# A change to a kernel

A Trainium2 kernel in Tile. Each change is traced through the code before it is run; then its result is given, and at the end why.

## The inputs

From the reference program:

~~~python
D_MODEL = 1024
BATCH = 1
SEQ = 1024
DEPTH = 2
GRID_W = 64
CTX_LEN = 256
HEAD_DIM = 64
GLA_HEADS = 4
NA_HEADS = 6
SWA_HEADS = 6
SWA_KV_HEADS = 2
GLA_W = GLA_HEADS * HEAD_DIM
NA_W = NA_HEADS * HEAD_DIM
SWA_W = SWA_HEADS * HEAD_DIM
SWA_KV_W = SWA_KV_HEADS * HEAD_DIM
MIX_WIDTH = GLA_W + NA_W + SWA_W
GLA_RANK = 16
GLA_TAU = 16.0
GLA_CHUNK = 64
NA_KH = 8
NA_KW = 16
NA_QW = 16
NA_CB = NA_KW + NA_QW
SWA_WINDOW = 128
SWA_BLOCK = 128
ROPE_THETA = 10000.0
NORM_EPS = 1e-6
D_FF = -(-8 * D_MODEL // (3 * 256)) * 256
IN_SPLITS = (GLA_W, GLA_W, GLA_W, GLA_W, GLA_RANK, GLA_RANK, NA_W, NA_W, NA_W, SWA_W, SWA_KV_W, SWA_KV_W)
IN_WIDTH = sum(IN_SPLITS)
kernel_name = 'hybrid_parallel_head_groups_dit'
_drawn_inputs = setup_inputs
def setup_inputs(seed: int = 0) -> dict:
    key = jax.random.key(seed)
    ks = jax.random.split(key, 24)
    f32 = jnp.float32
    D = D_MODEL
    def nrm(k, shape, s):
        return jax.random.normal(k, shape, f32) * s
    return {
        'x': nrm(ks[0], (BATCH, SEQ, D), 1.0),
        'c': nrm(ks[1], (BATCH, D), 1.0),
        'ctx': nrm(ks[2], (BATCH, CTX_LEN, D), 1.0),
        'c_ctx': nrm(ks[3], (D,), 1.0),
        'w_mod': nrm(ks[4], (DEPTH, D, 6 * D), 0.5 * D ** -0.5),
        'b_mod': nrm(ks[5], (DEPTH, 6 * D), 0.02),
        'norm_mix': 1.0 + nrm(ks[6], (DEPTH, D), 0.05),
        'norm_ffn': 1.0 + nrm(ks[7], (DEPTH, D), 0.05),
        'w_in': nrm(ks[8], (DEPTH, D, IN_WIDTH), D ** -0.5),
        'gla_wa2_f': nrm(ks[9], (DEPTH, GLA_RANK, GLA_W), GLA_RANK ** -0.5),
        'gla_ba_f': nrm(ks[10], (DEPTH, GLA_W), 0.5),
        'gla_wa2_b': nrm(ks[11], (DEPTH, GLA_RANK, GLA_W), GLA_RANK ** -0.5),
        'gla_ba_b': nrm(ks[12], (DEPTH, GLA_W), 0.5),
        'gla_norm': 1.0 + nrm(ks[13], (DEPTH, GLA_W), 0.05),
        'na_rpb': nrm(ks[14], (DEPTH, NA_HEADS, 2 * NA_KH - 1, 2 * NA_KW - 1), 0.1),
        'swa_sink': nrm(ks[15], (DEPTH, SWA_HEADS), 0.5),
        'w_out': nrm(ks[16], (DEPTH, MIX_WIDTH, D), MIX_WIDTH ** -0.5),
        'w_gate': nrm(ks[17], (DEPTH, D, D_FF), D ** -0.5),
        'w_up': nrm(ks[18], (DEPTH, D, D_FF), D ** -0.5),
        'w_down': nrm(ks[19], (DEPTH, D_FF, D), D_FF ** -0.5),
        'final_norm': 1.0 + nrm(ks[20], (D,), 0.05),
    }
def setup_inputs(seed=0):
    import zlib
    import numpy as np
    out = dict(_drawn_inputs(seed))
    spreads = {}
    factors = {'norm_mix': 3.772,
     'gla_wa2_f': 3.36,
     'gla_wa2_b': 3.295,
     'gla_norm': 7.884,
     'na_rpb': 8.0,
     'swa_sink': 8.0,
     'norm_ffn': 6.167}
    for name, (base, spread) in spreads.items():
        noise = np.random.default_rng([zlib.crc32(name.encode()), seed]).standard_normal(out[name].shape)
        drawn = base * np.exp(spread * noise) if base else spread * noise
        out[name] = jnp.asarray(drawn.astype(out[name].dtype))
    for name, factor in factors.items():
        out[name] = (out[name] * factor).astype(out[name].dtype)
    return out
~~~

## The kernel

This version passes the check below. Parts that the changes do not touch are left out, as marked.

~~~python
import math
from contextlib import ExitStack
import numpy as np
import concourse.bass as bass
import concourse.tile as tile
from concourse import mybir
from concourse.masks import make_identity
from concourse._compat import with_exitstack
F32 = mybir.dt.float32
F32R = mybir.dt.float32r
I32 = mybir.dt.int32
AF = mybir.ActivationFunctionType
# ... lines 13 to 17 left out
KD = 8
T = 1024
C = 256
N = T + C
DEPTH = 2
FF = 2816
NF = FF // 128
# ... lines 25 to 29 left out
def host_constants():
# ... lines 31 to 43 left out
    for half in range(2):
        for pi, (n, cs) in enumerate(((0, 0), (1, 8), (3, 32))):
            for r in range(8):
                rr = 8 * half + r
                r0 = min(max(rr - 4, 0), 8) - 4 * half
                for c in range(16):
                    cc = 16 * n + c
                    c0 = min(max(cc - 8, 0), 48) - cs
# ... lines 52 to 76 left out
def hybrid_layers(ctx: ExitStack, tc: tile.TileContext, A, K, out):
    nc = tc.nc
    V, S, G, PE, SY = nc.vector, nc.scalar, nc.gpsimd, nc.tensor, nc.sync
    cst = ctx.enter_context(tc.tile_pool(name="cst", bufs=1))
# ... lines 81 to 83 left out
    sm = ctx.enter_context(tc.tile_pool(name="sm", bufs=8))
    ps = ctx.enter_context(tc.tile_pool(name="ps", bufs=1, space=PSUM))
    dr = ctx.enter_context(tc.tile_pool(name="dr", bufs=1, space=DRAM))
    uid = [0]
    def nm(s):
        uid[0] += 1
        return f"{s}_{uid[0]}"
    def t_h(s, dt=F32R):
        return big.tile([128, N], dt, tag="h", name=nm(s), bufs=16)
    def t_s(s, dt=F32):
        return big.tile([128, N], dt, tag="s5", name=nm(s), bufs=9)
    def t_w2(s, shape=(128, 512), dt=F32):
        return wk.tile(list(shape), dt, tag="w2", name=nm(s), bufs=6)
    def t_ev(s):
        return wk.tile([128, 512], F32, tag="ev", name=nm(s), bufs=3)
    def t_rt(s):
        return wk.tile([128, 112], F32, tag="rt", name=nm(s), bufs=2)
    def t_p(s):
        return wk.tile([128, 640], F32, tag="p5", name=nm(s), bufs=4)
    def p_a(s):
        return ps.tile([128, 512], F32, tag="pa", name=nm(s), bufs=2)
    def p_b(s):
        return ps.tile([128, 512], F32, tag="pb", name=nm(s), bufs=3)
    def p_c(s):
        return ps.tile([128, 512], F32, tag="pc", name=nm(s), bufs=3)
# ... lines 109 to 112 left out
    def small(s, w=1):
        return sm.tile([128, w], F32, tag=f"s{w}", name=nm(s), bufs=7)
# ... lines 115 to 151 left out
    modT = [cst.tile([128, 2, 48], F32, name=f"modT{l}") for l in range(DEPTH)]
    av = [cst.tile([128, 2, 2, 8], F32, name=f"av{l}") for l in range(DEPTH)]
# ... lines 154 to 160 left out
    xmD = [dr.tile([128, T], F32, name=f"xmD{k}") for k in range(KD)]
    aD = [dr.tile([128, T], F32, name=f"aD{f}") for f in range(NF)]
# ... lines 163 to 171 left out
    def t_raw(name, shape, dt=F32):
        return wp.tile(shape, dt, tag="wr", name=nm(name), bufs=2)
    def run(gen):
        for _ in gen:
            pass
# ... lines 177 to 191 left out
    def split(raw, name, shape, engine=V):
# ... lines 193 to 197 left out
    def wcols(w, c0, engine=V):
# ... lines 199 to 201 left out
    def wtok(w, pieces, spare=()):
# ... lines 203 to 222 left out
    def modulation_first(l):
        acc = p_a("mod")
        for k in range(KD):
            ws = []
# ... lines 227 to 320 left out
    def square_sums(x, blks):
        ss = {}
        def add(k, blk):
# ... lines 324 to 335 left out
    def token_rstd(ss, n):
        pb = p_b("ssb")
# ... lines 338 to 342 left out
    def across(rq, n):
# ... lines 344 to 349 left out
        rs = t_w2("rs")
        S.activation(rs[:, :n], pr[:, :n], AF.Copy)
        return rs
    def modulate(l, which, x, rs, k, hh, hl, blk, pool):
        o, n = blk
        v = 1 if o == 1024 else 0
        a = av[l][:, which, v, k:k + 1]
        b = modT[l][:, v, 24 * which + k:24 * which + k + 1]
        hi, lo = hh[k][:, o:o + n], hl[k][:, o:o + n]
        t = t_ev("nt")[:, :n]
        if pool:
            G.tensor_tensor(t, x, rs, ALU.mult)
            S.activation(hi, t, AF.Identity, bias=b, scale=a)
            V.tensor_scalar(t, t, a, b, ALU.mult, ALU.add)
            V.tensor_tensor(lo, t, hi.bitcast(F32), ALU.subtract)
        else:
            V.scalar_tensor_tensor(t, x, a, rs, ALU.mult, ALU.mult)
            S.activation(hi, t, AF.Identity, bias=b)
            V.scalar_tensor_tensor(lo, t, b, hi.bitcast(F32), ALU.add, ALU.subtract)
    def block_rstd(ss, blk):
        rq = token_rstd(ss[blk[0]], blk[1])
        return lambda: across(rq, blk[1])
    def norm_block(l, which, x, rs, hh, hl, blk):
        o, n = blk
        for k in range(KD):
            modulate(l, which, x[k][:, o:o + n], rs[:, :n], k, hh, hl, blk, k % 2 == 1)
            yield
# ... lines 377 to 393 left out
        for d, (w2, b2) in enumerate((("gla_wa2_f", "gla_ba_f"), ("gla_wa2_b", "gla_ba_b"))):
# ... lines 395 to 422 left out
    def gla(l, hh, hl, ctx_out, before, given):
# ... lines 424 to 426 left out
        blks = (BC, B0, B1)
# ... lines 428 to 456 left out
        ws = wtok(w_in, ((512, 256), (1024, 32)))
# ... lines 458 to 500 left out
        def finish():
            fb = blks if ctx_out else blks[1:]
            pb = p_b("gms")
# ... lines 504 to 510 left out
            for p in range(2):
                c0, c1 = 20 * p, 20 * p + (20 if ctx_out else 16)
# ... lines 513 to 531 left out
    def gla_block(l, p, d, blk, visit, qT, kT, oT, vtile, st_in, full):
# ... lines 533 to 573 left out
        order = list(range(nch)) if d == 0 else list(range(nch - 1, -1, -1))
# ... lines 575 to 627 left out
    def store_parts(dst, src, o, n, scale, grid=False):
# ... lines 629 to 642 left out
    def swa_proj(l, hh, hl, ctx_out):
        w_in = A["w_in"][l]
        for g in range(2):
            ws = wtok(w_in, ((2208 + 192 * g, 192), (2592 + 64 * g, 64), (2720 + 64 * g, 64)), (2, 3) if g == 0 else ())
            for o, n in (BC, B0, B1):
                sts = []
                for j in range(n // 128):
                    t = o // 128 + j
                    pt = p_a("swp")
                    c0 = 0
                    if o == 1024 and not ctx_out:
                        c0 = 192
                    proj_tok(ws, hh, hl, t, pt[:, c0:320], c0, 320 - c0)
                    st = t_p("swst")
                    with tc.high_priority(600):
# ... lines 658 to 660 left out
                        if o < 1024:
# ... lines 662 to 670 left out
                            G.tensor_tensor(st[:, 0:256], st[:, 0:256], tm[:, 0:256], ALU.add)
                        else:
                            if c0:
                                G.memset(st[:, 128:192], 0.0)
                            V.tensor_copy(st[:, c0:256], pt[:, c0:256])
                    sts.append(st)
                    yield
                for i in range(1 if o == 1024 and not ctx_out else 0, 2):
                    tt = p_a("tab")
                    for j, st in enumerate(sts):
                        PE.transpose(tt[:, j * 128:(j + 1) * 128], st[:, 128 * i:128 * i + 128], ident)
                    with tc.high_priority(600):
                        store_parts(swD[l][2 * g + i], tt, o, n, qsc if i else -0.125)
    def nv_proj(l, hh, hl):
        w_in = A["w_in"][l]
        ws = wtok(w_in, ((1824, 384),), (3,))
        for t in range(10):
            pt = p_a("nvp")
            proj_tok(ws, hh, hl, t, pt, 0, 384)
            ev = t_ev("nvev")
            S.activation(ev[:, :384], pt[:, :384], AF.Copy)
            dst = vD[l][t * 128:(t + 1) * 128, :] if t < 8 else vcD[l][(t - 8) * 128:(t - 7) * 128, :]
            SY.dma_start(dst, ev[:, :384])
            yield
    def nqk_proj(l, hh, hl, ctx_out):
        w_in = A["w_in"][l]
        for p in range(3):
            for qk in range(2):
                w = wcols(w_in, 1056 + 384 * qk + 128 * p)
                for blk in (BC, B0, B1):
                    o, n = blk
                    if blk is BC and qk == 0 and not ctx_out:
                        continue
                    pt = p_a("nqk")
                    proj_T(w, hh, hl, blk, pt)
                    store_parts(naD[l][2 * p + qk], pt, o, n, 1.0 if qk else -0.125, qk == 0 and blk is not BC)
                    yield
# ... lines 708 to 718 left out
    def qk(dst, q, k, qs, ks):
        PE.matmul(dst, qs(q), ks(k[0]), start=True, stop=False)
        line[:] = [PE.matmul(dst, qs(q), ks(k[1]), start=False, stop=True)]
    def softmax_pair(nl, emit_loc, emit_ctx, bias, nsk, m, sums):
        sc = p_c("sc")
        pr = [t_p("P") if nsk is not None else wp.tile([128, 640], F32, tag="wx", name=nm("P"), bufs=8)
              for _ in range(2)]
# ... lines 726 to 728 left out
        for i in range(2 if nl else 0):
            sl.append(p_c("sl"))
            emit_loc(i, sl[i][:, 0:nl])
        for i in range(2):
            V.tensor_scalar(pr[i][:, nl:nl + 256], sc[:, i * 256:(i + 1) * 256], 1.0,
                            BIG if nsk is None else nsk[:, i:i + 1], ALU.mult, ALU.min, accum_out=m[:, i:i + 1])
            if nl:
                V.tensor_tensor_reduce(out=pr[i][:, 0:nl], in0=sl[i][:, 0:nl], in1=bias(i), scale=1.0,
                                       scalar=m[:, i:i + 1], op0=ALU.add, op1=ALU.min, accum_out=m[:, i:i + 1])
        for i in range(2):
            P = pr[i][:, 0:nl + 256]
            exps[:] = [S.activation(P, P, AF.Exp, bias=m[:, i:i + 1], scale=-1.0, accum_out=sums[:, i:i + 1])]
# ... lines 741 to 747 left out
    def turn_pair(pr, nck, banks):
        res = []
        for g, c in enumerate(range(0, nck, 2)):
            w = min(2, nck - c)
            tp = banks[g]("ptp")
            for cc in range(w):
                for i in range(2):
                    line[:] = [PE.transpose(tp[:, (cc * 2 + i) * 128:(cc * 2 + i + 1) * 128],
                                            pr[i][:, (c + cc) * 128:(c + cc + 1) * 128], ident)]
            pT = t_w2("pT")
# ... lines 758 to 761 left out
            res.append(pT)
        return res
    def pv_pair(pT, nck, vfun, op):
        for c in range(nck):
            for i in range(2):
                o = ((c % 2) * 2 + i) * 128
                line[:] = [PE.matmul(op[64 * i:64 * i + 64], vfun(i, c), pT[c // 2][:, o:o + 128],
                                     start=(c == 0), stop=(c == nck - 1), tile_position=(0, 64 * i))]
    def denominators(mins, sums, nt, nsk=None, grid=False):
        bc = t_w2("bc")
        n = 128 * nt
        rr = small("rr", 8)
        if nsk is not None:
            e = small("e", 8)
            V.tensor_tensor(e[:, :2 * nt].rearrange("p (j h) -> p j h", h=2),
                            mins[:, :2 * nt].rearrange("p (j h) -> p j h", h=2),
                            nsk.unsqueeze(1).to_broadcast([128, nt, 2]), ALU.subtract)
            S.activation(e[:, :2 * nt], e[:, :2 * nt], AF.Exp)
            V.tensor_tensor(sums[:, :2 * nt], sums[:, :2 * nt], e[:, :2 * nt], ALU.add)
        V.reciprocal(rr[:, :2 * nt], sums[:, :2 * nt])
        V.tensor_copy(bc[:, :n].rearrange("p (j c) -> p j c", c=64),
                      rr[:, :2 * nt].unsqueeze(2).to_broadcast([128, 2 * nt, 64]))
        rt = p_b("rrt")
        for j in range(nt):
            PE.transpose(rt[:, 128 * j:128 * j + 128], bc[:, 128 * j:128 * j + 128], ident)
        ys = t_w2("ys")
        dst, den = ys[:, :n], rt[:, :n]
        if grid:
            dst = dst.rearrange("p (r n c) -> p r n c", n=4, c=16)
            den = den.rearrange("p (n r c) -> p r n c", r=8, c=16)
        S.activation(dst, den, AF.Copy)
        return ys
    def normalised(ys, op, nt, grid=False):
        n = 128 * nt
        dst, num = ys[:, :n], op[:, :n]
        if grid:
            dst = dst.rearrange("p (r n c) -> p r n c", n=4, c=16)
            num = num.rearrange("p (n r c) -> p r n c", r=8, c=16)
        V.tensor_tensor(dst, dst, num, ALU.mult)
    def pipeline(tiles):
        late = []
        def step(scores=None):
            if scores is None or len(late) == 2:
                turns, values = late.pop(0)
# ... lines 806 to 811 left out
        for scores, turns, values in tiles:
            step(scores)
            late.append((turns, values))
            yield
        while late:
            step()
    def swa_mix(l, ctx_out):
        nn = N if ctx_out else T
        vsw = t_s("vsw")
        SY.dma_start(vsw.rearrange("p (t e) -> p t e", e=128), vswD[l].rearrange("(t p) e -> p t e", p=128))
        ks = [make_k(swD[l][2 * g + 1], 64, t_s) for g in range(2)]
        def tile(pair, qs, nsk, b, i, jt, nt, box):
            lo, hi = (max(i - 1, 0), min(i + 2, 8)) if i < 8 else (0, 0)
            m0 = 128 * (lo - i + 1) if i < 8 else 0
            cks = list(range(lo, hi)) + [8, 9]
            nl = 128 * (hi - lo)
            def qsl(x):
                return x[:, i * 128:(i + 1) * 128]
            def scores():
                if jt == 0:
                    box["m"], box["sums"] = small("m", 8), small("sums", 8)
                box[jt] = softmax_pair(
                    nl,
                    lambda a, dst: qk(dst, qs[a], ks[pair[a][0]], qsl, lambda x: x[:, lo * 128:hi * 128]),
                    lambda a, dst: qk(dst, qs[a], ks[pair[a][0]], qsl, lambda x: x[:, T:N]),
                    lambda a: swam[:, m0:m0 + nl], nsk,
                    box["m"][:, 2 * jt:2 * jt + 2], box["sums"][:, 2 * jt:2 * jt + 2])
            def vf(a, c):
                o = cks[c] * 128 + 64 * pair[a][0]
                return vsw[:, o:o + 64]
            def turns():
                box[jt] = turn_pair(box[jt], len(cks), (p_b, p_b, p_b))
                if jt == nt - 1:
                    box["ys"] = denominators(box["m"], box["sums"], nt, nsk)
            def values():
                if jt == 0:
                    box["op"] = p_b("swo")
                op = box["op"]
                pv_pair(box[jt], len(cks), vf, op[:, 128 * jt:128 * jt + 128])
                if jt == nt - 1:
                    ys = box["ys"]
                    normalised(ys, op, nt)
                    for a in range(2):
                        r0 = 640 + 64 * (3 * pair[a][0] + pair[a][1])
                        G.dma_start(yD[l][b][r0:r0 + 64, :], ys[64 * a:64 * a + 64, :128 * nt])
            return scores, turns, values
        def tiles():
            for pair in (((0, 0), (0, 1)), ((1, 0), (1, 1)), ((0, 2), (1, 2))):
                qs = [make_q(swD[l][2 * g + j // 2], 64 * (j % 2), nn, t_s) for g, j in pair]
                h0, h1 = [3 * g + j for g, j in pair]
                nsk = rev(nsink[l], h0, [[h1 - h0, 2]])
                for b, grp in enumerate(((0, 1, 2, 3), (4, 5, 6, 7), (8, 9))[:3 if ctx_out else 2]):
                    box = {}
                    for jt, i in enumerate(grp):
                        yield tile(pair, qs, nsk, b, i, jt, len(grp), box)
# ... lines 867 to 870 left out
    def na_mix(l, ctx_out):
        nn = N if ctx_out else T
        vctx = t_s("vctx")
        SY.dma_start(vctx[:, 0:768].rearrange("p (t e) -> p t e", e=384), vcD[l].rearrange("(t p) e -> p t e", p=128))
        def tile(p, qs, ks, half, n, nt, gms, vw, box):
            ctx_tile = half == 2
            def qsl(x):
                o = T + 128 * n if ctx_tile else (4 * half + n) * 128
                return x[:, o:o + 128]
            def ksl(x):
                return x[:, 0:T].rearrange("p (r c) -> p r c", c=64)[:, 4 * half:4 * half + 12, CS[n]:CS[n] + 32]
            def scores():
                if n == 0:
                    box["m"], box["sums"] = small("m", 8), small("sums", 8)
                box[n] = softmax_pair(
                    0 if ctx_tile else 384,
                    lambda j, dst: qk(dst, qs[j], ks[j], qsl, ksl),
                    lambda j, dst: qk(dst, qs[j], ks[j], qsl, lambda x: x[:, T:N]),
                    lambda j: gms[j][:, PAT[n] * 384:(PAT[n] + 1) * 384],
                    None, box["m"][:, 2 * n:2 * n + 2], box["sums"][:, 2 * n:2 * n + 2])
            def vf(a, c):
                if c < 3 and not ctx_tile:
                    o = ((n % 2) * 4 + half + c) * 128 + 64 * a
                    return vw[n // 2][:, o:o + 64]
                o = (c if ctx_tile else c - 3) * 384 + 128 * p + 64 * a
                return vctx[:, o:o + 64]
            def turns():
                box[n] = turn_pair(box[n], 2 if ctx_tile else 5, (p_a, p_a, p_b))
                if n == nt - 1:
                    box["ys"] = denominators(box["m"], box["sums"], nt, grid=not ctx_tile)
            def values():
                if n == 0:
                    box["op"] = p_b("nao")
                op = box["op"]
                pv_pair(box[n], 2 if ctx_tile else 5, vf, op[:, n * 128:(n + 1) * 128])
                if n == nt - 1:
                    normalised(box["ys"], op, nt, grid=not ctx_tile)
                    G.dma_start(yD[l][half][256 + 128 * p:384 + 128 * p, :], box["ys"][:, :128 * nt])
            return scores, turns, values
        def tiles():
            for p in range(3):
# ... lines 912 to 919 left out
                if ctx_out:
                    box = {}
                    for n in range(2):
                        yield tile(p, qs, ks, 2, n, 2, None, vw, box)
                gts = []
                for i in range(2):
                    gt = t_raw("gt", [128, 16, 48])
                    h = 2 * p + i
                    t = rpD[l]
                    for r in range(8):
                        src = bass.AP(tensor=t.tensor, offset=t.offset + h * RP_H * RP_W + r * RP_W,
                                      ap=[[1, 16], [RP_W, 16], [1, 48]])
                        SY.dma_start(gt[16 * r:16 * r + 16], src)
                    gts.append(gt)
                for half in range(2):
                    gms = []
                    for i in range(2):
                        gm = t_s("gm")
                        SY.dma_start(gm[:, 0:1152], K["nam"][half])
                        a0 = 4 - 4 * half
                        for pi in range(3):
                            v = gm[:, pi * 384:(pi + 1) * 384].rearrange("p (a b) -> p a b", b=32)
                            G.tensor_tensor(v, v, rev(gts[i], (15 - a0) * 48 + 47 - PCOL[pi], [[-48, 12], [-1, 32]]),
                                            ALU.add)
                        gms.append(gm)
                    box = {}
                    for n in range(4):
                        yield tile(p, qs, ks, half, n, 4, gms, vw, box)
        return pipeline(tiles())
    def out_proj(l, blks):
        yh, yl = [t_h("yh") for _ in range(KD)], [t_h("yl") for _ in range(KD)]
        x = [t_s("x") for _ in range(KD)]
        nn = N if len(blks) == 3 else T
        for k in range(KD):
            SY.dma_start(x[k][:, :nn], xD[l][:, k, :nn])
        ss, add = square_sums(x, blks)
        with tc.issue_after(exps[0].ins):
            S.preload_act_table(AF.Silu)
        def part(grp):
            for o, n in grp:
                for k in range(KD):
                    r = t_w2("yr")
                    SY.dma_start(r[:, :n], yD[l][blkidx[o]][128 * k:128 * k + 128, :])
                    S.activation(yh[k][:, o:o + n], r[:, :n], AF.Copy)
                    V.tensor_tensor(yl[k][:, o:o + n], r[:, :n], yh[k][:, o:o + n].bitcast(F32), ALU.subtract)
            for m in range(KD):
                w = wcols(A["w_out"][l], 128 * m)
                for o, n in grp:
                    pt = either(p_a, p_c, "op")
                    proj_T(w, yh, yl, (o, n), pt)
                    v = 1 if o == 1024 else 0
# ... lines 971 to 989 stand in the diff
            wg = wcols(A["w_gate"][l], 128 * f)
            wu = wcols(A["w_up"][l], 128 * f)
            r = t_raw("wd", [128, D])
            SY.dma_start(r, A["w_down"][l, 128 * f:128 * f + 128, :])
            wd = split(r, "wd", [128, D])
            for o, n in blks if f < NF - 1 else last:
                pg = p_a("pg")
                proj_T(wg, hh, hl, (o, n), pg)
                pu = p_a("pu")
                proj_T(wu, hh, hl, (o, n), pu)
                a = t_w2("a")
                S.activation(a[:, :n], pg[:, :n], AF.Silu)
                V.tensor_tensor(a[:, :n], a[:, :n], pu[:, :n], ALU.mult)
                ah, al = t_w2("ah", dt=F32R), t_w2("al", dt=F32R)
                S.activation(ah[:, :n], a[:, :n], AF.Copy)
                V.tensor_tensor(al[:, :n], a[:, :n], ah[:, :n].bitcast(F32), ALU.subtract)
                yield (f, (o, n), None)
                v = 1 if o == 1024 else 0
                for m in range(KD):
                    pd = either(p_b, p_c, "pd")
                    for i, (w, b) in enumerate(((wd[0], ah), (wd[0], al), (wd[1], ah))):
                        PE.matmul(pd[:, :n], w[:, m * 128:(m + 1) * 128], b[:, :n], start=(i == 0), stop=(i == 2))
                    V.scalar_tensor_tensor(x[m][:, o:o + n], pd[:, :n], modT[l][:, v, 40 + m:41 + m],
                                           x[m][:, o:o + n], ALU.mult, ALU.add)
                    if f == NF - 1 and last is blks:
                        add(m, (o, n))
                yield (f, (o, n), ss)
    def t_x(s, dt=F32R):
        return wp.tile([128, 2, 512], dt, tag="wx", name=nm(s), bufs=8)
# ... lines 1019 to 1086 stand in the diff
                G.tensor_tensor(s3, a11, a21, ALU.subtract)
                yield made(s3)
                G.tensor_tensor(s2, s1, a11, ALU.subtract)
                yield made(s2)
                G.tensor_tensor(s3, a12, s2, ALU.subtract)
                yield made(s3)
                yield made(a22)
        feed = weights()
# ... lines 1095 to 1148 stand in the diff
            t = (t_h if f < 16 else t_s)("ha", F32R)
            r = t_w2("ar")
            SY.dma_start(r, aD[f][:, o:o + 512])
            hs.append([t[:, 0:512], t[:, 512:1024]])
            halve(hs[f], r)
        x = []
        for m in range(KD):
            pt = either(p_a, p_b, "pd")
            for f0 in range(0, NF, KD):
                nf = min(KD, NF - f0)
                r = t_raw("wr", [128, KD, 128])
                SY.dma_start(r[:, 0:nf], A["w_down"][l][128 * f0:128 * (f0 + nf), 128 * m:128 * m + 128]
                             .rearrange("(k p) f -> p k f", p=128))
                wh, wl = split(r[:, 0:nf], "wd", [128, nf, 128])
                for f in range(f0, f0 + nf):
                    for q, (w, b) in enumerate(((wh, 0), (wh, 1), (wl, 0))):
                        PE.matmul(pt, w[:, f - f0, :], hs[f][b], start=(f == 0 and q == 0),
                                  stop=(f == NF - 1 and q == 2))
            if m % 2 == 0:
                xm = t_s("xm") if m < 4 else t_p("xm")
                xm2 = xm[:, 512:1024] if m < 4 else t_p("xm")[:, 0:512]
                xm = xm[:, 0:512]
            else:
                xm = xm2
            SY.dma_start(xm, xmD[m][:, o:o + 512])
            V.scalar_tensor_tensor(xm, pt, modT[l][:, 0, 40 + m:41 + m], xm, ALU.mult, ALU.add)
            x.append(xm)
            yield
        for t0 in range(0, 512, 128):
            final_block(x, gain, (t0, 128), o)
            yield
    def final_block(x, gain, blk, base=0):
        for t0 in range(blk[0], blk[0] + blk[1], 128):
            tp = [p_b("ft"), p_c("ft")]
            sq = small("fs", 8)
            fr = sq[:, 2:3]
            for i in range(2):
                for k in range(4):
                    PE.transpose(tp[i][:, k * 128:(k + 1) * 128], x[4 * i + k][:, t0:t0 + 128], ident)
                S.activation(t_ev("fj"), tp[i], AF.Square, accum_out=sq[:, i:i + 1])
            V.tensor_tensor(fr, sq[:, 0:1], sq[:, 1:2], ALU.add)
            inverse_root(fr, fr, 1.0 / D, 1)
            fo = wp.tile([128, D], F32, tag="wx", name=nm("fo"), bufs=8)
            for i in range(2):
                V.scalar_tensor_tensor(fo[:, 512 * i:512 * i + 512], tp[i], fr, gain[:, 512 * i:512 * i + 512],
                                       ALU.mult, ALU.mult)
            SY.dma_start(out[0, base + t0:base + t0 + 128, :], fo)
    def first_load(blk):
# ... lines 1197 to 1200 left out
        for j in range(nt):
            r = t_s("xr")[:, :D]
            t0 = o + j * 128
            src = A["x"][0, t0:t0 + 128, :] if o < T else A["ctx"][0, t0 - T:t0 - T + 128, :]
            SY.dma_start(r, src)
            S.activation(t_w2("junk", (128, D), mybir.dt.bfloat16), r, AF.Square, accum_out=sq[:, j:j + 1])
            raws.append(r)
        inverse_root(sq[:, :nt], sq[:, :nt], 1.0 / D, nt)
        return raws, across(sq, n)
    def first_turn(blk, raws, k, dst):
        n = blk[1]
        tp = p_b("xt")
        for j in range(n // 128):
            PE.transpose(tp[:, j * 128:(j + 1) * 128], raws[j][:, k * 128:(k + 1) * 128], ident)
        S.activation(dst, tp[:, :n], AF.Copy)
        SY.dma_start(xD[0][:, k, blk[0]:blk[0] + n], dst)
        return tp[:, :n]
    ctx_raws, ctx_rs = first_load(BC)
    ctx_x = [t_s("xc") for _ in range(2)]
    def ctx_part(k):
        return ctx_x[k // 4][:, (k % 4) * C:(k % 4 + 1) * C]
    for k in range(KD):
        first_turn(BC, ctx_raws, k, ctx_part(k))
    modulation_first(0)
    for l in range(DEPTH):
        ctx_out = l < DEPTH - 1
        blks = (BC, B0, B1) if ctx_out else (B0, B1)
        if l == 0:
            hh, hl = [t_h("hh") for _ in range(KD)], [t_h("hl") for _ in range(KD)]
            def first_context():
                for k in range(KD):
                    modulate(0, 0, ctx_part(k), ctx_rs[:, :C], k, hh, hl, BC, k % 2 == 1)
            held = {}
            def first_fetch(blk):
                held[blk] = first_load(blk)
            def first_norm(blk):
                raws, rs = held[blk]
                for k in range(KD):
                    xt = first_turn(blk, raws, k, t_p("xe")[:, :blk[1]])
                    modulate(0, 0, xt, rs[:, :blk[1]], k, hh, hl, blk, False)
            given = [wcols(A["w_in"][0], c0, e) for c0, e in ((256, G), (0, G))]
            first_context()
            first_fetch(B0)
            before = {(B0[0], 0): [lambda: first_norm(B0)], (B0[0], 1): [lambda: first_fetch(B1)],
                      (B1[0], 0): [lambda: first_norm(B1)], (B1[0], 1): [load_constants, lambda: prep(0)]}
        else:
            for k in range(KD):
                SY.dma_start(xD[l][:, k, :T], x[k][:, :T])
            given = ()
            before = {(B1[0], 0): pending, (B1[0], 1): [lambda: prep(1)]}
        chain, finish = gla(l, hh, hl, ctx_out, before, given)
        rest = modulation(l, 4, 12, lambda: t_raw("wm", [128, 1024]), p_a) if l == 0 else iter(())
        proj = seq(swa_proj(l, hh, hl, ctx_out), nv_proj(l, hh, hl), nqk_proj(l, hh, hl, ctx_out))
        proj = merge(proj, rest, 2, 1)
# ... lines 1255 to 1263 stand in the diff
                run(down_block(l, o, gain))
            pending = []
            continue
        ahead = iter(())
        if ctx_out:
            ahead = seq(iter((None,) * 12), modulation_aside(l + 1, 0, 12, t_p("mpart"), lambda: halves(t_s("macc")),
                                                             lambda: t_s("sel")[:, 0:512]))
        last = blks if ctx_out else (B0, (512, 256), (768, 256))
        if not ctx_out:
            gain = t_s("gain")[:, 0:D]
            SY.dma_start(gain, A["final_norm"].rearrange("(o d) -> o d", o=1).broadcast_to([128, D]))
        pending = []
        for step in merge(ffn(l, x, hh, hl, blks, last), ahead, 3, 2):
            if step is None:
                continue
            f, blk, ss = step
            if ss is None:
                if f == 0 and blk == blks[-2]:
                    last_norm()
                if f == NF - 1:
                    for job in pending:
                        job()
                continue
            if f == NF - 1 and not ctx_out:
                pending = [lambda blk=blk: final_block(x, gain, blk)]
            if f == NF - 1 and ctx_out:
                rs = block_rstd(ss, blk)
                pending = [lambda m=l + 1, rs=rs, blk=blk: run(norm_block(m, 0, x, rs(), hh, hl, blk))]
    for job in pending:
        job()
_INS = ['x', 'c', 'ctx', 'c_ctx', 'w_mod', 'b_mod', 'norm_mix', 'norm_ffn', 'w_in', 'gla_wa2_f', 'gla_ba_f',
        'gla_wa2_b', 'gla_ba_b', 'gla_norm', 'na_rpb', 'swa_sink', 'w_out', 'w_gate', 'w_up', 'w_down', 'final_norm']
_OUTS = [((1, 1024, 1024), 'float32')]
def kernel(**inputs):
    import numpy as _np
    import concourse.bacc as _bacc
    import concourse.tile as _tile
    from concourse import mybir as _mybir
    from concourse.bass_utils import run_bass_kernel_spmd as _run
    nc = _bacc.Bacc("TRN2", target_bir_lowering=False, num_devices=1)
    arrays, ins, consts = {}, {}, {}
    for name in _INS:
        a = _np.ascontiguousarray(inputs[name])
        arrays[f"in_{name}_dram"] = a
        ins[name] = nc.dram_tensor(f"in_{name}_dram", a.shape, _mybir.dt.from_np(a.dtype), kind="ExternalInput").ap()
    for name, a in host_constants().items():
        arrays[f"in_const_{name}_dram"] = a
        consts[name] = nc.dram_tensor(f"in_const_{name}_dram", a.shape, _mybir.dt.from_np(a.dtype),
                                      kind="ExternalInput").ap()
    outs = []
    for i, (shape, dtype) in enumerate(_OUTS):
        dt = _mybir.dt.from_np(_np.dtype(dtype))
        outs.append(nc.dram_tensor(f"out_{i}_dram", shape, dt, kind="ExternalOutput").ap())
# ... lines 1317 to 1321 left out
~~~

## The check

Each version is built for the chip and then run in the instruction-level simulator with its race detector on. The run must end, and the outputs must be finite and agree with the reference within bounds. A version can fail by a data race, a semaphore race, a deadlock, NaN or inf, wrong values, a read of memory that it has not written, or a refusal by the build. The simulator fills memory that was never written with NaN and refuses most reads of bytes that still belong to an earlier tile. Tile gives a tile its slot at its first write; tiles of one tag take their slots in the order in which the code first writes them, while other ready work may be reordered; a deadlock over slots is found when the kernel is built.

## Change 1, to the kernel above

~~~diff
--- before.py
+++ after.py
@@ -971,19 +971,36 @@
                     V.scalar_tensor_tensor(x[m][:, o:o + n], pt[:, :n], modT[l][:, v, 16 + m:17 + m],
                                            x[m][:, o:o + n], ALU.mult, ALU.add)
                     add(m, (o, n))
+                    if len(blks) == 2:
+                        G.dma_start(xmD[m][:, o:o + n], x[m][:, o:o + n])
                 yield
         run(part(blks[:-1]))
-        scales = []
         def norms():
             for blk in blks[:-1]:
                 rs = block_rstd(ss, blk)
                 yield
-                scales.append(rs())
-                yield from norm_block(l, 1, x, scales[-1], yh, yl, blk)
+                r = rs()
+                for k in range(KD):
+                    xv, pool = x[k][:, blk[0]:blk[0] + blk[1]], k % 2 == 1
+                    if len(blks) == 2:
+                        scaled(l, xv, r, k, yh, yl, blk)
+                    else:
+                        modulate(l, 1, xv, r[:, :blk[1]], k, yh, yl, blk, pool)
+                    yield
         run(merge(part(blks[-1:]), norms(), 1, 2))
-        rs = block_rstd(ss, blks[-1])()
-        scales.append(rs)
-        return x, yh, yl, lambda: run(norm_block(l, 1, x, rs, yh, yl, blks[-1])), scales[-2:]
+        rs = block_rstd(ss, blks[-1])
+        if len(blks) == 2:
+            return x, yh, yl, rs
+        rs = rs()
+        return x, yh, yl, lambda: run(norm_block(l, 1, x, rs, yh, yl, blks[-1]))
+    def scaled(l, xv, rs, k, hh, hl, blk):
+        o, n = blk
+        b = modT[l][:, 0, 24 + k:25 + k]
+        V.scalar_tensor_tensor(xv, xv, av[l][:, 1, 0, k:k + 1], rs[:, :n], ALU.mult, ALU.mult)
+        parts(xv, b, (hh[k][:, o:o + n], hl[k][:, o:o + n]))
+    def parts(v, b, dst):
+        S.activation(dst[0], v, AF.Identity, bias=b)
+        V.scalar_tensor_tensor(dst[1], v, b, dst[0].bitcast(F32), ALU.add, ALU.subtract)
     def ffn(l, x, hh, hl, blks, last):
         ss, add = square_sums(x, blks)
         for f in range(NF):
@@ -1019,68 +1036,82 @@
     def halve(dst, v):
         S.activation(dst[0], v, AF.Copy)
         V.tensor_tensor(dst[1], v, dst[0].bitcast(F32), ALU.subtract)
-    def token_sums(l, x, scales, yh, yl):
-        def part(t, o):
-            return [t[i][:, o:o + 512] for i in range(2)]
-        ops = {w: [None] * 4 for w in ("b11", "b21", "b22", "t1", "t2", "t3", "t4")}
-        a, b = av[l][:, 1, 0], modT[l][:, 0, 24:32]
-        for k in range(KD):
-            SY.dma_start(xmD[k], x[k][:, 0:T])
-        extra = [0]
-        def room(s):
-            extra[0] += 1
-            if extra[0] in (1, 2, 4):
-                t = t_x(s)
-                return [t[:, 0], t[:, 1]]
-            return part2(t_s(s, F32R))
-        def part2(t):
-            return [t[:, 0:512], t[:, 512:1024]]
+    def token_sums(l, x, yh, yl, rs, ops):
+        def half(t, j):
+            return t[:, 512 * j:512 * j + 512]
+        def whole(t):
+            v = t.rearrange("p a b -> p (a b)") if len(t.shape) == 3 else t
+            return [half(v, 0), half(v, 1)]
+        db = sm.tile([128, 4], F32, tag="db", name=nm("db"), bufs=1)
+        V.tensor_tensor(db, modT[l][:, 0, 28:32], modT[l][:, 0, 24:28], ALU.subtract)
+        r = rs()
+        a = av[l][:, 1, 0]
+        def scale(kk):
+            xv = half(x[kk], 1)
+            V.scalar_tensor_tensor(xv, xv, a[:, kk:kk + 1], r, ALU.mult, ALU.mult)
         for k in range(4):
-            u = {}
-            for i, kk in ((1, k), (2, k + 4)):
-                for j in (2, 1):
-                    t = t_w2("u")
-                    V.scalar_tensor_tensor(t, x[kk][:, 512 * (j - 1):512 * j], a[:, kk:kk + 1], scales[j - 1],
-                                           ALU.mult, ALU.mult)
-                    S.activation(t, t, AF.Identity, bias=b[:, kk:kk + 1])
-                    u[i, j] = t
-            ops["b11"][k] = part((yh[k], yl[k]), 0)
-            ops["b21"][k] = part((yh[k + 4], yl[k + 4]), 0)
-            ops["b22"][k] = part((yh[k + 4], yl[k + 4]), 512)
-            ops["t1"][k] = part((yh[k], yl[k]), 512)
-            V.tensor_tensor(u[1, 1], u[1, 2], u[1, 1], ALU.subtract)
-            halve(ops["t1"][k], u[1, 1])
-            G.tensor_tensor(u[1, 2], u[2, 2], u[1, 2], ALU.subtract)
-            ops["t3"][k] = room("t3")
-            halve(ops["t3"][k], u[1, 2])
-            halve(ops["b22"][k], u[2, 2])
-            V.tensor_tensor(u[2, 2], u[2, 2], u[1, 1], ALU.subtract)
-            ops["t2"][k] = room("t2")
-            halve(ops["t2"][k], u[2, 2])
-            G.tensor_tensor(u[2, 1], u[2, 1], u[2, 2], ALU.subtract)
-            ops["t4"][k] = room("t4")
-            halve(ops["t4"][k], u[2, 1])
-        return ops
-    def gates_seven(l, ops):
+            scale(k)
+            v11, v12 = half(x[k], 0), half(x[k], 1)
+            V.tensor_tensor(v11, v12, v11, ALU.subtract)
+            ops["t1"][k] = [half(yh[k], 1), half(yl[k], 1)]
+            halve(ops["t1"][k], v11)
+        yield
+        for k in range(4):
+            scale(k + 4)
+            b2 = modT[l][:, 0, 28 + k:29 + k]
+            t1, v12, v21, v22 = half(x[k], 0), half(x[k], 1), half(x[k + 4], 0), half(x[k + 4], 1)
+            ops["b22"][k] = [half(yh[k + 4], 1), half(yl[k + 4], 1)]
+            ops["t3"][k] = whole(t_s("t3", F32R)) if k != 1 else whole(t_x("t3"))
+            ops["t4"][k] = whole(t_s("t4", F32R)) if k != 0 else whole(t_x("t4"))
+            G.tensor_tensor(t1, v22, t1, ALU.subtract)
+            G.tensor_tensor(v12, v22, v12, ALU.subtract)
+            G.tensor_tensor(v21, v21, t1, ALU.subtract)
+            parts(v12, db[:, k:k + 1], ops["t3"][k])
+            if k == 0:
+                ops["t2"][k] = whole(t_x("t2"))
+            elif k == 1:
+                ops["t2"][k] = whole(t_s("t2", F32R))
+            else:
+                j = 2 * (k - 2)
+                ops["t2"][k] = [[t[j][:, T:N], t[j + 1][:, T:N]] for t in (yh, yl)]
+            if k < 2:
+                parts(t1, b2, ops["t2"][k])
+            else:
+                for i in range(2):
+                    parts(t1[:, 256 * i:256 * i + 256], b2, [d[i] for d in ops["t2"][k]])
+            parts(v22, b2, ops["b22"][k])
+            halve(ops["t4"][k], v21)
+            yield
+    def gates_seven(l, x, yh, yl, rs):
         order = ("b11", "b21", "t1", "t3", "t2", "b22", "t4")
         jobs = [(f, w) for f in range(0, NF, 2) for w in ("w_gate", "w_up")]
+        early = 4
+        ops = {w: [None] * 4 for w in order}
+        for k in range(4):
+            ops["b11"][k] = [yh[k][:, 0:512], yl[k][:, 0:512]]
+            ops["b21"][k] = [yh[k + 4][:, 0:512], yl[k + 4][:, 0:512]]
+        def load(f, name, i):
+            t = t_raw("wr", [128, KD, 128])
+            c0 = 128 * (f + i)
+            SY.dma_start(t, A[name][l][:, c0:c0 + 128].rearrange("(k p) f -> p k f", p=128))
+            tv = t.rearrange("p k f -> p (k f)")
+            return tv[:, 0:512], tv[:, 512:1024]
+        def made(v):
+            t = t_x("ws")
+            dst = [t[:, 0], t[:, 1]]
+            halve(dst, v)
+            return dst
         def weights():
-            for f, name in jobs:
-                r = []
-                for i in range(2):
-                    t = t_raw("wr", [128, KD, 128])
-                    c0 = 128 * (f + i)
-                    SY.dma_start(t, A[name][l][:, c0:c0 + 128].rearrange("(k p) f -> p k f", p=128))
-                    tv = t.rearrange("p k f -> p (k f)")
-                    r.append((tv[:, 0:512], tv[:, 512:1024]))
-                (a11, a12), (a21, a22) = r
-                def made(v):
-                    t = t_x("ws")
-                    dst = [t[:, 0], t[:, 1]]
-                    halve(dst, v)
-                    return dst
+            for f, name in jobs[:early]:
+                a11, a12 = load(f, name, 0)
                 yield made(a11)
                 yield made(a12)
+            for j, (f, name) in enumerate(jobs):
+                a11, a12 = load(f, name, 0)
+                a21, a22 = load(f, name, 1)
+                if j >= early:
+                    yield made(a11)
+                    yield made(a12)
                 s1, s2, s3 = t_w2("s1"), t_w2("s2"), t_w2("s3")
                 G.tensor_tensor(s1, a21, a22, ALU.add)
                 yield made(s1)
@@ -1095,54 +1126,76 @@
         ready = [next(feed) for _ in range(3)]
         def product(i, bank, start):
             w, b = ready.pop(0), ops[order[i]]
-            n = next(feed, None)
-            if n is not None:
-                ready.append(n)
+            new = next(feed, None)
+            if new is not None:
+                ready.append(new)
             for k in range(4):
                 wv = [t.rearrange("p (k f) -> p k f", f=128)[:, k] for t in w]
                 for q, (p, m) in enumerate(((0, 0), (0, 1), (1, 0))):
-                    PE.matmul(bank, wv[p], b[k][m], start=(start and k == 0 and q == 0), stop=(k == 3 and q == 2),
-                              skip_group_check=not start)
-        gates = None
-        for j, (f, name) in enumerate(jobs):
-            up = name == "w_up"
-            pa, pb, pc, pd = p_a("q1"), p_b("q2"), p_c("q5"), (p_b if j % 2 else p_c)("q7")
-            c = [t_p("gs")[:, 0:512] for _ in range(4)] if not up else [None] * 4
-            def result(i):
-                if up:
-                    c[i] = t_ev("us")
-                return c[i]
-            def done(i):
-                if not up:
-                    S.activation(c[i], c[i], AF.Silu)
-                    return
-                G.tensor_tensor(c[i], c[i], gates[i], ALU.mult)
-                SY.dma_start(aD[f + i // 2][:, 512 * (i % 2):512 * (i % 2) + 512], c[i])
-            product(0, pa, True)
+                    pieces = b[k][m] if isinstance(b[k][m], list) else [b[k][m]]
+                    n = 512 // len(pieces)
+                    for c, v in enumerate(pieces):
+                        PE.matmul(bank[:, n * c:n * c + n], wv[p], v, start=(start and k == 0 and q == 0),
+                                  stop=(k == 3 and q == 2), skip_group_check=not start)
+        gates = {}
+        def result(j, i):
+            c = t_ev("us") if j % 2 else t_p("gs")[:, 0:512]
+            gates[j, i] = c
+            return c
+        def done(j, i):
+            c, f = gates[j, i], jobs[j][0]
+            if j % 2 == 0:
+                S.activation(c, c, AF.Silu)
+                return
+            G.tensor_tensor(c, c, gates.pop((j - 1, i)), ALU.mult)
+            SY.dma_start(aD[f + i // 2][:, 512 * (i % 2):512 * (i % 2) + 512], c)
+            gates.pop((j, i))
+        def first_sum(j, pa, pb):
             p1 = t_w2("p1")
             S.activation(p1, pa, AF.Copy)
+            V.tensor_tensor(result(j, 0), p1, pb, ALU.add)
+            done(j, 0)
+        def first_products(j, pa, pb):
+            product(0, pa, True)
             product(1, pb, True)
-            V.tensor_tensor(result(0), p1, pb, ALU.add)
-            done(0)
+            return pa, pb
+        sums = token_sums(l, x, yh, yl, rs, ops)
+        held = {}
+        for j in range(2):
+            held[j] = first_products(j, p_a("q1"), p_b("q2"))
+            first_sum(j, *held[j])
+            if j == 0:
+                next(sums)
+        held[2] = first_products(2, p_c("q1"), p_b("q2"))
+        next(sums)
+        held[3] = first_products(3, p_b("q1"), p_b("q2"))
+        run(sums)
+        for j in range(len(jobs)):
+            if j < early:
+                pa, pb = held.pop(j)
+            else:
+                pa, pb = first_products(j, p_a("q1"), p_b("q2"))
+            if j not in (0, 1):
+                first_sum(j, pa, pb)
+            pc, pd = p_c("q5"), (p_b if j % 2 and j >= early else p_c)("q7")
             product(2, pc, True)
             p5 = t_w2("p5")
             S.activation(p5, pc, AF.Copy)
             product(3, pd, True)
-            c22 = result(3)
+            c22 = result(j, 3)
             S.activation(c22, pd, AF.Copy)
             product(4, pa, False)
             u2 = t_w2("u2")
             S.activation(u2, pa, AF.Copy)
             G.tensor_tensor(p5, p5, u2, ALU.add)
             G.tensor_tensor(c22, c22, p5, ALU.add)
-            done(3)
+            done(j, 3)
             product(5, pc, False)
-            V.tensor_tensor(result(1), u2, pc, ALU.add)
-            done(1)
+            V.tensor_tensor(result(j, 1), u2, pc, ALU.add)
+            done(j, 1)
             product(6, pd, False)
-            V.tensor_tensor(result(2), u2, pd, ALU.add)
-            done(2)
-            gates = c
+            V.tensor_tensor(result(j, 2), u2, pd, ALU.add)
+            done(j, 2)
     def down_block(l, o, gain):
         hs = []
         for f in range(NF):
@@ -1255,9 +1308,9 @@
         run(merge(chain(), proj, 1, 1, False))
         run(merge(seq(finish(), swa_mix(l, ctx_out)), proj, 1, 1))
         run(na_mix(l, ctx_out))
-        x, hh, hl, last_norm, scales = out_proj(l, blks)
+        x, hh, hl, last_norm = out_proj(l, blks)
         if not ctx_out:
-            gates_seven(l, token_sums(l, x, scales, hh, hl))
+            gates_seven(l, x, hh, hl, last_norm)
             gain = t_s("gain")[:, 0:D]
             SY.dma_start(gain, A["final_norm"].rearrange("(o d) -> o d", o=1).broadcast_to([128, D]))
             for o in (0, 512):
~~~

### Trace

1. Hunks, in order.
 - `out_proj`: for two blocks, adds `G.dma_start(xmD[m]...)` per block. `norms` calls `scaled` (in place on `x`, columns 0:512) instead of `norm_block`. The return value becomes four items, the last being the lambda of `block_rstd`.
 - New `scaled` and `parts`: SBUF `x`, `yh`, `yl`.
 - `token_sums`: now a generator working in place in `x`. It takes a `db` tile in `sm`, seven `t_s` tiles (tag s5), three `t_x` tiles (tag wx), and columns T:N of `yh[0..3]` and `yl[0..3]`.
 - `weights`: the first four jobs deliver a11, a12 early and load that block again later.
 - `product`: accepts lists of pieces.
 - Job loop: banks for jobs 0 to 3 are held, and results are keyed `(j, i)`.
 - Call site: four values unpacked, `gates_seven(l, x, hh, hl, last_norm)`.

2. Do the raw residuals reach `xmD` before `x` is overwritten? The DMA stands right after the residual add. It is issued for `part(blks[:-1])` and again for `part(blks[-1:])`, so each `xmD[m]` gets columns 0:512 and 512:1024. The in-place write of B0 comes later in `scaled`, that of B1 in `scale(kk)`. Both are writes after a tracked read of a pool tile, so they wait for the DMA's semaphore. `add(m, (o, n))` also precedes the overwrite. Its body is left out, but it is given the unscaled x at that point. `SY.dma_start(xm, xmD[m][:, o:o + 512])` is a tracked read of a DRAM tile, ordered although the queue differs.

3. Is everything scaled exactly once? B0: `norms` runs k = 0..7 on 0:512. B1: `scale(k)` for k = 0..3 before the first yield, and `scale(k + 4)` in the second loop. `r = rs()` gives a `t_w2` of 512 columns, and `half` gives 512. `norms` writes `yh[k][:, 0:512]` while `part(B1)` uses 512:1024, disjoint. The run of the merge ends before the seven products. b11 and b21 read 0:512 of all eight pairs, all written by then.

4. Algebra with v = x·a·r and B = v + b. t1 = B12 − B11 = v12 − v11, bias cancels, `halve` without bias. t3 = B22 − B12 = v22 − v12 + (b2 − b1), and `db` is columns 28:32 minus 24:28. t2 = B22 − t1 = (v22 − t1) + b2, `parts(t1, b2, ...)`. t4 = B21 − t2 = v21 − (v22 − t1), bias cancels, and the Pool line subtracts the unbiased `t1`. b22 = v22 + b2. v22 is never overwritten after `scale`. `v12` is overwritten only after t1 was made. All seven operands agree with the old ones.

5. The pieces. For k = 2, j = 0: `[[yh[0][:, T:N], yh[1][:, T:N]], [yl[0].., yl[1]..]]`; for k = 3, j = 2. Each piece has 256 columns, and the tile is N = 1280 wide. No `ctx_out` in this layer, so no block uses those columns. Writing: `[d[i] for d in ops["t2"][k]]` gives hi and lo of piece i, from t1 columns 256i. Reading: n = 512 // 2, bank columns 256c. Same mapping, written in `run(sums)` before the first `product(4, ...)`.

6. Does a piece restart a bank? Lists occur only in t2, used by `product(4, pa, False)`, so start is false. The bits of `pa` were set on all 512 columns by `product(0, pa, True)`. A clear hits one bank, and each held pair has banks of its own, so a later start cannot clear held sums. The ScalarE copy of `pa` leaves the bits alone, as the Trainium skill's PSUM page says.

7. PSUM slots (pa 2, pb 3, pc 3). j=0: pa, pb; j=1: pa, pb; each pb is freed after `first_sum`. j=2: pc, pb. j=3: pb, pb. Held: pa 2, pb 3, pc 1. Could `across`, whose bank is in left-out lines, be starved? `rs()` runs in the first `next(sums)`, with one pa held and pb free, so any tag has room. Main j=0 takes two pc, making 3 of 3; j=1 reuses them after their reads. j=2 has its own pc plus two. j=3: q1 in pb, two pc. From j=4: pa, pb, pc and pd alternating, as before. No wait loops back.

8. Slots of s5 (9): x holds 8. First writes: t3[0] takes the ninth. After k=0, `x[0]` and `x[4]` have had their last access; t2[1] and t4[1] take them. x1, x5 go to t3[2], t4[2]; x2, x6 to t3[3], t4[3]. Seven in all, then `gain` gets a slot of x3 or x7. No tile waits on a later reader.

9. wx (8 slots). Nine weight pairs are written by the end of held[2], six of them consumed by products that need only b11 and b21. t2[0] and t4[0] then enter, two more weights follow, then t3[1]. Three permanent, three ready and one in use is at most seven. w2 (6): r, two p1 that die early, then s1, s3, s2 while r lives; p1 of j=2 comes after r's last use. wr (2): each load follows all emitted reads of the tile two before.

10. Feed order. Initial three plus eight makes eleven by the end of the early part: eight are a11, a12 of jobs 0..3, then s1, s3, s2 of job 0. Main j=0 pops s1, s3, s2, s3, a22 against products 2 to 6. j=3 is followed by job 4's a11, a12, popped by `first_products(4)`. Last job: `next(feed, None)` ends quietly and the counts match, 22·7 weights.

11. Results. gs(0,0) is popped in early `first_sum(1)`. Main j=0 makes (0,3), (0,1), (0,2), popped in j=1. j=2 and j=3 call `first_sum` once each. p5 holds at most four, ev three rotating tiles.

12. Legality: Pool touches only SBUF; each Vector op has at most one PSUM tensor; matmul operands are F32R written by ScalarE or VectorE. Space: only `db`, 16 bytes before padding, is new. The total cannot be formed, since constants are left out.

13. Weighing: no fault followed. The riskiest access is t2 in columns T:N of `yh[0..3]` and `yl[0..3]`, closed by `[d[i] for d in ops["t2"][k]]` matching `bank[:, n * c:n * c + n]`. What remains uncertain is `db`'s few bytes and the unseen bodies of `across` and `add`. The forecast is a pass.

Verdict before the run: it passes the check (chance of passing: 84 in 100).

### Result

The version passed the check. It also gave the right result on a Trainium2 chip.

## Why change 1 passed

A near version produced NaN or inf:

~~~text
NonfiniteError: xmD0_125 has 65536 nan elements, 100%
~~~

From that version to this one:

~~~diff
--- before.py
+++ after.py
@@ -972,4 +972,6 @@
                                            x[m][:, o:o + n], ALU.mult, ALU.add)
                     add(m, (o, n))
+                    if len(blks) == 2:
+                        G.dma_start(xmD[m][:, o:o + n], x[m][:, o:o + n])
                 yield
         run(part(blks[:-1]))
@@ -982,5 +984,4 @@
                     xv, pool = x[k][:, blk[0]:blk[0] + blk[1]], k % 2 == 1
                     if len(blks) == 2:
-                        SY.dma_start(xmD[k][:, blk[0]:blk[0] + blk[1]], xv)
                         scaled(l, xv, r, k, yh, yl, blk)
                     else:
~~~

The riskiest place is the copy of the residuals into `xmD`, because `x` is now overwritten in place. In the near version the copy stood in `norms()`, under `for blk in blks[:-1]`. With `blks = (B0, B1)` that saves only columns 0:512.

B1 is scaled elsewhere, by `scale(kk)` in `token_sums`, and no line there writes `xmD`. `down_block(l, o, gain)` reads `SY.dma_start(xm, xmD[m][:, o:o + 512])` for o = 0 and 512. The message counts 65536 NaN elements at 100%, which is 128 × 512, one such half of `xmD0`. That it is the o = 512 read is likely, since the message names no columns.

This version puts `G.dma_start(xmD[m][:, o:o + n], x[m][:, o:o + n])` into `part`. That runs for `blks[:-1]` and for `blks[-1:]`, so both halves are stored. The line stands after the residual add and before any scaling. Tile tracks the later in-place writes as writes after that read, and the later load as a read after the DRAM write.

The rule comes from the check's statement that memory never written holds NaN, and from the message.

The trace in hindsight. Step 2 decided it: it found the copy issued for both calls of `part` and placed before the overwrite. The recount agrees on seven `t_s` tiles, three `t_x` tiles, 22 jobs of seven weights, and PSUM held at pa 2, pb 3, pc 1. The pass settles the doubts over `across`, `add` and the bytes for `db`, whose deciding lines or totals are left out. The trace did not name the missing half as the way this copy could fail, though its columns "0:512 and 512:1024" cover it.

To carry over. When a tensor saved for later starts being overwritten in place, list the blocks each save loop visits and compare their columns with every later load. A loop over `blks[:-1]` leaves the last block unsaved.
